# A change to a kernel

A Trainium2 kernel in raw Bass. Each change is traced through the code before it is run; then its result is given, and at the end why.

## The inputs

From the reference program:

~~~python
D_MODEL = 1024
BATCH = 1
SEQ = 256
DEPTH = 1
GRID_W = 64
CTX_LEN = 256
MLA_HEADS = 8
MLA_Q_RANK = 256
MLA_KV_RANK = 256
MLA_NOPE = 64
MLA_ROPE = 32
MLA_V = 64
MLA_SCALE = (MLA_NOPE + MLA_ROPE) ** -0.5
Q_BLOCK = 128
RET_HEADS = 4
RET_DK = 128
RET_DV = 128
RET_CHUNK = 128
D_FF = 2816
CONV_WIDTH = 3
ROPE_BASE = 10000.0
EPS = 1e-6
MLA_WIDTH = MLA_HEADS * MLA_V
RET_WIDTH = RET_HEADS * RET_DV
MIX_WIDTH = MLA_WIDTH + RET_WIDTH
IN_SIZES = (MLA_Q_RANK, MLA_KV_RANK, MLA_ROPE, RET_HEADS * RET_DK, RET_HEADS * RET_DK, RET_WIDTH, RET_WIDTH)
IN_SPLITS = tuple(int(v) for v in np.cumsum(IN_SIZES)[:-1])
IN_COLS = int(sum(IN_SIZES))
DEPTH_2 = 2
N_A_LAYERS = DEPTH_2 // 2
N_B_LAYERS = DEPTH_2 - N_A_LAYERS
CHUNK = 128
GMLP_WIDTH = 2 * D_MODEL
GMLP_GROUPS = 16
GMLP_GROUP_DIM = GMLP_WIDTH // GMLP_GROUPS
N_HEADS = 16
HEAD_DIM = D_MODEL // N_HEADS
FFN_HIDDEN = -(-8 * D_MODEL // (3 * 256)) * 256
_drawn_inputs = setup_inputs
def setup_inputs(seed=0):
    out = dict(first_inputs(seed))
    for name, value in second_inputs(seed + 1).items():
        if name != "x":
            out[name + "_2"] = value
    return out
def setup_inputs(seed=0):
    import zlib
    import numpy as np
    out = dict(_drawn_inputs(seed))
    spreads = {}
    factors = {'g_norm1': 8.0,
     'g_q': 8.0,
     'w_uq': 2.672,
     'g_kv': 8.0,
     'g_ret': 8.0,
     'g_norm2': 8.0,
     'conv_b': 8.0,
     'g_final': 2.728,
     'ada_b_2': 2.688,
     'pre_mix_g_2': 3.007,
     'post_ffn_g_2': 2.966,
     'a_b_in_2': 64.0,
     'a_ln_g_2': 56.347,
     'a_ln_b_2': 64.0,
     'kv_ada_b_2': 8.0,
     'kv_norm_g_2': 4.241,
     'k_norm_g_2': 8.0,
     'b_q_norm_g_2': 7.738,
     'post_mix_g_2': 5.688,
     'a_b_s_2': 7.993}
    for name, (base, spread) in spreads.items():
        noise = np.random.default_rng([zlib.crc32(name.encode()), seed]).standard_normal(out[name].shape)
        drawn = base * np.exp(spread * noise) if base else spread * noise
        out[name] = __import__('jax').numpy.asarray(drawn.astype(out[name].dtype))
    for name, factor in factors.items():
        out[name] = (out[name] * factor).astype(out[name].dtype)
    return out
~~~

## The kernel

This version passes the check below. Parts that the changes do not touch are left out, as marked.

~~~python
from contextlib import ExitStack
import numpy as np
import concourse.bass as bass
from concourse import mybir
ALU = mybir.AluOpType
ACT = mybir.ActivationFunctionType
AX = mybir.AxisListType
F32 = mybir.dt.float32
F32R = mybir.dt.float32r
P = 128
TOK = 256
NT = TOK // P
D = 1024
KD = D // P
# ... lines 15 to 18 left out
MLA_SCALE = QK ** -0.5
RH, RDK = 4, 128
FF = 2816
NFF = FF // P
# ... lines 23 to 25 left out
FH, FD = 16, 64
# ... lines 27 to 30 left out
HALF = 512
CONST_PARTS = [("ident", 128), ("ones", 128), ("tri", 128), ("neg", 128), ("cos_r", 128),
               ("sin_r", 128), ("cos_m", 32), ("sin_m", 32), ("diff", 512)]
CONST_AT = {}
# ... lines 35 to 67 left out
COL = {}
for _t, _rows in enumerate(VEC_TILES):
# ... lines 70 to 75 left out
CKV = 544
# ... lines 77 to 82 left out
U_UNIT = [GM_U + 2 * GM_ORDER.index(("u", b)) for b in range(4)]
O_UNIT = [GM_U + 2 * GM_ORDER.index(("o", b)) for b in range(4)]
# ... lines 85 to 90 left out
N_CTX, N_X, N_RET, N_FF0, N_MIX1, N_FF1, N_KV, N_MIX2, N_FOX, N_FF2 = range(10)
GROUPS = [
    ("first",),
    ("gate_shift", N_FF0), ("scale_gate", N_FF0),
    ("shift_scale", N_MIX1), ("gate_shift", N_FF1), ("scale_gate", N_FF1),
    ("shift_scale", N_KV),
    ("shift_scale", N_MIX2), ("gate_shift", N_FF2), ("scale_gate", N_FF2),
]
GATE_SLOT = {1: 0, 2: 1, 4: 0, 5: 1, 8: 0, 9: 1}
# ... lines 100 to 103 left out
def _spread(group, at):
    for k, u in enumerate(at):
        ADA_AFTER.setdefault(u, []).append(8 * group + k)
LOOP_GROUP = {0: 3, 1: 6}
# ... lines 108 to 114 left out
ADA_AFTER[127] = [79]
EXTRACT_AFTER = {7: 1}
EX_COLS = {"shift_scale": (0, 16), "gate_shift": (8, 16), "scale_gate": (0, 8)}
EX_BANKS = {1: (6, 7, 0), 2: (0, 2, 3), 3: (0, 0, 0), 4: (4, 2, 3), 5: (6, 2, 3), 6: (0, 0, 0), 7: (7, 7, 7),
            8: (5, 6, 7), 9: (0, 2, 3)}
TURN_BANKS = [(4, 5, 6, 7), (1, 2, 3, 0), (0, 1, 0, 1), (0, 1, 6, 7), (0, 1, 6, 7), (0, 1, 6, 7), (4, 5, 6, 7),
              (4, 5, 6, 7), (0, 1, 0, 1), (0, 1, 6, 7)]
HEADS_BANK = 4
GATE_BANK = (4, 6, 6, 6)
# ... lines 124 to 129 stand in the diff
SQ_N = [2, 2, 6, 0, 3, 3, 2, 0, 3, 2, 3, 2, 0, 0, 3, 2, 3]
SQ_BASE = [sum(SQ_N[:r]) for r in range(len(SQ_N) + 1)]
WHOLE = (R_C, R_RET, R_LN, R_KH, R_QH)
RT_N = [1 if r in WHOLE and r != R_RET else 2 for r in range(17)]
MS_STEP = {R_C: 1, R_RET: 2, R_LN: 4, R_KH: 5, R_QH: 6}
RT_N[R_FIN] = 1
RT_BASE = [sum(RT_N[:r]) for r in range(len(RT_N) + 1)]
RT_BASE[R_MIX1] = RT_BASE[R_FIN]
RT_BASE[R_FIN] = RT_BASE[R_MIX1] + 2
XN_N = [0, 2, 2, 3, 3, 3, 3, 0, 2, 3]
XN_BASE = [sum(XN_N[:n]) for n in range(len(XN_N) + 1)]
X_FF0, X_FIN, X_END, X_PM1, X_PF1, X_PM2, X_PF2 = (3 * i for i in range(7))
HALVED = {u: n + 1 for n, u in enumerate((17, 18, 50, 51, 74, 75, 107, 108, 128, 129))}
# ... lines 143 to 146 left out
def build(nc, a, out):
    ctx = ExitStack()
    with ctx:
# ... lines 150 to 165 left out
        hraw = sb("hraw", [P, 2, HALF])
        eps = sb("eps", [P, 1])
        eps_sq = sb("eps_sq", [P, 1])
        junk = hraw[:, :, :].rearrange("p a c -> p (a c)")
        cs = sb("cs", [P, 24])
        cs4 = sb("cs4", [P, KD, 4], F32R)
        cs0 = sb("cs0", [P, 4])
        modf = sb("modf", [P, 2, 16, 2])
        mod = sb("mod", [P, 10, 2, KD])
# ... lines 175 to 203 left out
        hh = in_h("hh", 0, [P, KD, TOK], F32R)
        hl = in_h("hl", 8, [P, KD, TOK], F32R)
# ... lines 206 to 208 left out
        for k, (place, kb) in enumerate(((in_h, 0), (in_h, 8), (in_r, 0), (in_r, 8), (in_r, 32), (in_r, 40))):
            mod1_w.append(place(f"mod1_w{k}", kb, [P, UNIT])[:, :])
        ch = in_r("ch", 0, [P, KD, TOK], F32R)
        cl = in_r("cl", 8, [P, KD, TOK], F32R)
# ... lines 213 to 220 left out
        rtmp = hraw[:, 0, :]
        rtmp_pool = hraw[:, 1, :]
# ... lines 223 to 253 left out
        hh2 = in_r("hh2", 16, [P, KD, TOK], F32R)
        hl2 = in_r("hl2", 24, [P, KD, TOK], F32R)
        wf_hi = in_r("wf_hi", 8, [P, KD * FH], F32R)
        wf_lo = in_r("wf_lo", 8.5, [P, KD * FH], F32R)
# ... lines 258 to 266 left out
        ps = ctx.enter_context(nc.psum_tensor("ps", [P, 8, HALF], F32))
        def const(name):
            at = CONST_AT[name]
            return con[:, at:at + dict(CONST_PARTS)[name]]
# ... lines 271 to 277 left out
        def column(name, first=0, k=0):
            at = COL[(name, first)] + k
            return col[:, at:at + 1]
        def columns(name, k, n, first=0):
            at = COL[(name, first)] + k
# ... lines 283 to 343 left out
        t_raw = sem("t_raw")
        t_hi = sem("t_hi")
        t_lo = sem("t_lo")
# ... lines 347 to 456 left out
        units.append(k_major(a["kv_w_2"], 0, KD, 2048, 2048 + FH))
# ... lines 458 to 467 left out
        for g in range(10):
            if g < 3:
                w, bias, c0 = a["w_ada"][0], a["b_ada"][0], g * 2048
            elif g < 6:
                w, bias, c0 = a["ada_w_2"][0], a["ada_b_2"][0], (g - 3) * 2048
            elif g == 6:
                w, bias, c0 = a["kv_ada_w_2"], a["kv_ada_b_2"], 0
            else:
                w, bias, c0 = a["ada_w_2"][1], a["ada_b_2"][1], (g - 7) * 2048
            ada.append((w[:, c0:c0 + 2048], bias[c0:c0 + 2048].rearrange("(r c) -> r c", r=1)))
# ... lines 478 to 480 left out
        def _(dve):
# ... lines 482 to 486 left out
            def lo_part(u, s, i=None):
                more = 0 if i is None else 4 * i
# ... lines 489 to 492 left out
            def ada_part(v):
                g, k = v // 8, v % 8
                dve.wait_ge(au_loaded[v % 2], 16 * (v // 2 - 2))
                at = (16 if g > 2 else 0) + k
# ... lines 497 to 500 left out
                nc.vector.scalar_tensor_tensor(acc[:, :], au[:, v % 2, :], cs[:, at:at + 1], acc[:, :],
# ... lines 502 to 506 left out
            def extract_columns(g):
# ... lines 508 to 511 left out
                gains = {N_FF0: ("g_norm2", 0), N_MIX1: ("pre_mix_g_2", 0), N_FF1: ("pre_ffn_g_2", 0),
                         N_KV: ("kv_norm_g_2", 0), N_MIX2: ("pre_mix_g_2", 8), N_FF2: ("pre_ffn_g_2", 8)}[n]
                gain = columns(gains[0], gains[1], KD)
                if kind == "shift_scale":
                    nc.vector.tensor_copy(mod[:, n, 1, :], ps[:, ba, 0:8])
                    nc.vector.scalar_tensor_tensor(mod[:, n, 0, :], ps[:, ba, 8:16], 1.0, gain, ALU.add,
                                                   ALU.mult).then_inc(ex_taken, 1)
                elif kind == "gate_shift":
                    nc.vector.tensor_copy(mod[:, n, 1, :], ps[:, ba, 0:8]).then_inc(ex_taken, 1)
                else:
                    nc.vector.scalar_tensor_tensor(mod[:, n, 0, :], ps[:, ba, 0:8], 1.0, gain, ALU.add,
                                                   ALU.mult).then_inc(ex_taken, 1)
            def extract_gate(g):
# ... lines 525 to 531 left out
                for h, bank in ((0, b0), (1, b1)):
                    dve.wait_ge(ex_done, e + 2 + h)
                    to = gate[:, GATE_SLOT[g], h * HALF:(h + 1) * HALF]
                    if g in POST_G:
                        ins = nc.vector.tensor_tensor(to, ps[:, bank, :], postg[:, h * HALF:(h + 1) * HALF], ALU.mult)
                    else:
                        ins = nc.vector.tensor_copy(to, ps[:, bank, :])
# ... lines 539 to 572 left out
            def rstd(r, scale, src=None):
                c0, c1 = R_AT[r], R_AT[r + 1]
                nc.vector.tensor_scalar(ms[:, c0:c1], ss[:, c0:c1] if src is None else src, scale, EPS, ALU.mult,
# ... lines 576 to 584 left out
            def normalise(r, t, parts):
                src = xn if r == R_MIX1 else x
                row_rstd(r, t)
                for i, cc in enumerate(parts):
                    nc.vector.tensor_scalar(xn[:, t, cc], src[:, t, cc], rs_of(r, t), None, ALU.mult)\
                        .then_inc(xn_ready, 1)
            whole, halves = (slice(0, D),), (slice(0, HALF), slice(HALF, D))
            def evac_low(n, lo, hi, pairs):
                for j in pairs:
                    k = 2 * j + 1
                    dve.wait_ge(turned, 4 * TURN_NO[n] + 2 * (j // 2) + 2)
                    dve.wait_ge(t_lo, 8 * n + max(k - 3, 0))
                    at = (j % 2) * TOK
                    nc.vector.tensor_scalar(hraw[:, 1, at:at + TOK], ps[:, TURN_BANKS[n][2 * (j // 2) + 1], at:at + TOK],
                                            mod[:, n, 0, k:k + 1], mod[:, n, 1, k:k + 1], ALU.mult, ALU.add)\
                        .then_inc(d_raw, 1)
# ... lines 601 to 606 stand in the diff
                b0 = bank + 2 * t + cc.start // HALF
                return ps[:, b0:b0 + (cc.stop - cc.start) // HALF, :].rearrange("p a c -> p (a c)")
            def residual(t, parts, slot, ready, bank):
                for i, cc in enumerate(parts):
                    dve.wait_ge(*ready[i])
                    link(nc.vector.tensor_tensor(xn[:, t, cc], acc_part(t, cc, bank), gate[:, slot, cc], ALU.mult))
                    nc.vector.tensor_tensor(x[:, t, cc], x[:, t, cc], xn[:, t, cc], ALU.add).then_inc(x_ready, 1)
            def normed_rows(place, last_unit, slot, r, x_base, bank=0):
                def product(t, cc):
# ... lines 616 to 636 left out
            nc.vector.memset(mod[:, N_RET, 0, 0:4], 1.0)
            nc.vector.memset(mod[:, N_RET, 1, :], 0.0)
            nc.vector.memset(mod[:, N_FOX, 0, :], 1.0)
            link(nc.vector.memset(mod[:, N_FOX, 1, :], 0.0))
# ... lines 641 to 643 left out
            def mod1_low(i, cc=slice(0, UNIT), done=0):
# ... lines 645 to 650 left out
            for t, rows in enumerate(VEC_ROWS):
# ... lines 652 to 654 left out
            nc.vector.tensor_copy(mod[:, N_RET, 0, 4:8], columns("g_ret", 0, 4))
# ... lines 656 to 663 left out
            mod1_low(4, slice(0, D))
            mod1_low(4, slice(D, UNIT), 1)
# ... lines 666 to 670 left out
            for j, n in ((0, N_X), (1, N_CTX)):
                nc.vector.tensor_copy(mod[:, n, 1, :], modf[:, 1, 0:8, j])
                ins = nc.vector.scalar_tensor_tensor(mod[:, n, 0, :], modf[:, 1, 8:16, j], 1.0,
                                                     columns("g_norm1", 0, KD), ALU.add, ALU.mult)
# ... lines 675 to 679 left out
            evac_low(N_X, hl, hh, range(4))
# ... lines 681 to 696 left out
            def rope_m(xv, t, h, first, buf):
# ... lines 698 to 784 left out
            def head_norms(g):
# ... lines 786 to 788 left out
                for t in range(NT):
# ... lines 790 to 795 left out
                    to = o[:, t, HALF + cc.start:HALF + cc.stop]
# ... lines 797 to 832 left out
            def conv(pp, c, i=None):
# ... lines 834 to 836 left out
                def tap(which, half):
                    k = COL[("conv_w", 0 if which == 0 else 88 * P)] + half * NFF + pp
                    w = col[:, bass.ds(k + more, 1)] if i is not None else col[:, k:k + 1]
                    if which == 0:
                        to, src = hu[:, c, half, 1:TOK], ps[:, bank, half * TOK:half * TOK + TOK - 1]
                    else:
                        to, src = hu[:, c, half, 0:TOK - 1], ps[:, bank, half * TOK + 1:half * TOK + TOK]
# ... lines 844 to 937 left out
            for b, (before, after) in enumerate((((), ()), ((64, 65), (66, 67)), ((68, 69), (70, 71)),
# ... lines 939 to 946 left out
                for q in range(2):
                    bias = bcast(bc[:, nb % 4, :].rearrange("p (g t) -> p g t", g=4)[:, 2 * q:2 * q + 2, :], 2, NT)
# ... lines 949 to 969 left out
            def mixer_low(j):
                at = (j % 2) * TOK
                for side in range(2):
                    k = 2 * j + side
                    dve.wait_ge(t_hi, 8 * N_MIX2 + k + 1)
                    nc.vector.tensor_tensor(hl2[:, k, :], hraw[:, side, at:at + TOK], hh2[:, k, :].bitcast(F32),
                                            ALU.subtract).then_inc(t_lo, 1)
# ... lines 977 to 1043 left out
            def scaled_queries(t):
                c = R_AT[R_QH] + t * FH
                to = qa[t][:, :, 0:FD]
# ... lines 1047 to 1080 left out
            def fox_half(half):
# ... lines 1082 to 1084 left out
                for t in range(NT):
                    sums = prec[:, 16 * half + t:16 * half + 16:2]
                    to = o_f[:, t, half * HALF:(half + 1) * HALF]
                    ins = nc.vector.tensor_tensor(to.rearrange("p (h c) -> p h c", h=8),
# ... lines 1089 to 1091 left out
            def fox_gated(half, t):
                cc = slice(half * HALF, (half + 1) * HALF)
# ... lines 1094 to 1096 left out
            for h in range(FH):
# ... lines 1098 to 1104 left out
                if h < 8:
                    first = 3 * (h // 2) + h % 2
                    for n in range(first, first + 1 + h % 2):
# ... lines 1108 to 1119 left out
                if h == 12:
                    evac_low(N_FOX, hl, hh, (0,))
            evac_low(N_FOX, hl, hh, (1,))
# ... lines 1123 to 1126 left out
            evac_low(N_FOX, hl, hh, (2,))
            take(WO + 2)
            evac_low(N_FOX, hl, hh, (3,))
# ... lines 1130 to 1132 left out
            next_rows(R_FF2, N_FF2, WO + 4, 9)
# ... lines 1134 to 1136 left out
        def _(act):
            def hi_part(u, i=None):
# ... lines 1139 to 1141 left out
                more = 0 if i is None else 4 * i
# ... lines 1143 to 1145 left out
                nc.scalar.activation(wh[:, s % 2, 0:n], raw[:, u % RAW, 0:n], ACT.Copy).then_inc(hi_done, 1)
            def front_high(u):
# ... lines 1148 to 1152 left out
                nc.scalar.activation(wh[:, s % 2, 0:D], raw[:, u % RAW, 0:D], ACT.Copy).then_inc(hi_first, 1)
                nc.scalar.activation(wh[:, s % 2, D:], raw[:, u % RAW, D:], ACT.Copy).then_inc(hi_done, 1)
            def front_first(u):
                act.wait_ge(raw_loaded[u % RAW], 32 * (u // RAW + 1))
                act.wait_ge(w_used, split_no(u) - 1)
                nc.scalar.activation(wh[:, split_no(u) % 2, 0:D], raw[:, u % RAW, 0:D], ACT.Copy).then_inc(hi_first, 1)
            def front_second(u):
                nc.scalar.activation(wh[:, split_no(u) % 2, D:], raw[:, u % RAW, D:], ACT.Copy).then_inc(hi_done, 1)
            def squares(r, pieces, sqj=junk, first=0):
                for j, src in enumerate(pieces, first):
# ... lines 1163 to 1167 left out
            def root(r, c0=None, c1=None, step=0):
                if c0 is None:
# ... lines 1170 to 1172 left out
            def row_root(r, t, split=False):
                c = R_AT[r]
                if not split:
                    act.wait_ge(sq_done, SQ_BASE[r] + t + 1)
                    nc.scalar.activation(rt[:, c + t:c + t + 1], ss[:, c + t:c + t + 1], ACT.Sqrt, scale=1.0 / D,
                                         bias=eps[:, :]).then_inc(rt_ready, 1)
                else:
                    act.wait_ge(sq_done, SQ_BASE[r] + 3)
                    act.wait_ge(beta_ready, links[0])
                    nc.scalar.activation(rt[:, c + 1:c + 2], ss[:, c + 2:c + 3], ACT.Sqrt, scale=1.0 / D,
                                         bias=rt[:, c + 2:c + 3]).then_inc(rt_ready, 1)
            def row_squares(r, t, src, ready):
                parts = (slice(0, D),) if t == 0 else (slice(0, HALF), slice(HALF, D))
                for i, cc in enumerate(parts):
                    act.wait_ge(*ready[i])
                    squares(r, [src(t, cc)], junk, t + i)
                    if t == 1 and i == 0:
                        c = R_AT[r]
                        act.wait_ge(sq_done, SQ_BASE[r] + 2)
                        nc.scalar.activation(rt[:, c + 2:c + 3], ss[:, c + 1:c + 2], ACT.Identity, scale=1.0 / D,
                                             bias=eps[:, :]).then_inc(beta_ready, 1)
# ... lines 1194 to 1206 left out
            def whole_squares(r, x_base):
                for t in range(NT):
                    act.wait_ge(x_ready, x_base + 2 * t + 1)
                    squares(r, [x_rows(t, slice(0, D))], junk, t)
                    row_root(r, t)
            def x_squares(r, x_base):
                row_squares(r, 0, x_rows, ((x_ready, x_base + 1),))
                row_squares(r, 1, x_rows, ((x_ready, x_base + 2), (x_ready, x_base + 3)))
            links = [0]
            used = [2]
            def root_table():
                nc.scalar.activation(credit[:, used[0]:used[0] + 1], ident[:, 0:1], ACT.Sqrt)
# ... lines 1219 to 1233 stand in the diff
                k = SPLIT[i]
                act.wait_ge(au_loaded[k] if k < 2 else mod1_loaded[k - 2], 16)
                held = [j for j in range(i) if SPLIT_SLOT[j] == SPLIT_SLOT[i]]
                if held:
                    act.wait_ge(mod1_used, CHUNK_ORDER.index(SPLIT[held[-1]]) + 1)
                for cc in parts:
                    nc.scalar.activation(wh[:, SPLIT_SLOT[i], cc], mod1_w[k][:, cc], ACT.Copy).then_inc(m_hi, 1)
            act.wait_ge(in_ident, 16)
            nc.scalar.activation(credit[:, 15:16], ident[:, 0:1], ACT.Silu)
# ... lines 1243 to 1245 left out
            nc.scalar.activation(cs4[:, :, 0:2], cs[:, 0:16].rearrange("p (j k) -> p k j", j=2), ACT.Copy)\
                .then_inc(cs_ready, 1)
            act.wait_ge(cs0_zero, 1)
            nc.scalar.activation(cs0[:, 0:2], cs[:, 0:16:8], ACT.Copy).then_inc(cs_ready, 1)
# ... lines 1250 to 1262 left out
            mod1_high(4, (slice(0, D), slice(D, UNIT)))
            act.wait_ge(mod1_used, CHUNK_ORDER.index(4) + 1)
            hi_part(0)
            for q in range(4):
                act.wait_ge(m1_sum, q + 1)
                nc.scalar.activation(m1[0:4, q * HALF:(q + 1) * HALF], ps[0:4, q, :], ACT.Copy).then_inc(m1_act, 1)
# ... lines 1269 to 1271 left out
            evac_high(N_X, hh, range(4))
            def take_evac(out_, src, fn=ACT.Copy):
# ... lines 1274 to 1286 left out
            def masks(h):
# ... lines 1288 to 1291 left out
                nc.scalar.activation(mask[:, h, 2:4, :], diff, ACT.Exp, scale=lg[:, 0, h:h + 1],
                                     bias=lg[:, 2, h:h + 1])
                nc.scalar.activation(mt[:, h % 2], diff, ACT.Exp, scale=lg[:, 1, 4 + h:5 + h],
                                     bias=lg[:, 2, 4 + h:5 + h]).then_inc(mask_exp, 1)
# ... lines 1296 to 1321 left out
            for kc in range(2):
                act.wait_ge(c_turned, 1)
                nc.scalar.activation(cqt[:, kc, :], ps[:, 2, kc * TOK:(kc + 1) * TOK], ACT.Copy,
                                     scale=column("g_q", 0, kc)).then_inc(ct_ready, 1)
            for kc in range(2):
                act.wait_ge(c_turned, 2 + kc)
                nc.scalar.activation(ckt[:, kc, :], ps[:, (1, 3)[kc], :], ACT.Copy,
                                     scale=column("g_kv", 0, kc)).then_inc(ct_ready, 1)
            for t in range(NT):
                for part, (h0, h1) in enumerate(((0, 5), (5, 8))):
                    act.wait_ge(q_proj, 2 * t + part + 1)
                    nc.scalar.activation(qk_st[:, t, h0:h1, :],
                                         ps[:, 4 + 2 * t + part, 0:(h1 - h0) * QK].rearrange("p (h c) -> p h c",
                                                                                              h=h1 - h0),
                                         ACT.Copy).then_inc(q_evac, 1)
            for q in range(4):
                act.wait_ge(q_turned, 2)
                nc.scalar.activation(qt_m[:, 2 * q:2 * q + 2, :],
                                     ps[0:QK, q, :].rearrange("p (h t) -> p h t", h=2), ACT.Copy,
                                     scale=MLA_SCALE).then_inc(qt_ready, 1)
            def turn_keys(t):
                for half in range(2):
                    act.wait_ge(k_turned, 2 * t + half + 1)
                    nc.scalar.activation(kt_m[:, 4 * half:4 * half + 4, t * P:(t + 1) * P],
                                         ps[0:QK, 2 * (t % 2) + half, :].rearrange("p (h c) -> p h c", h=4),
                                         ACT.Copy).then_inc(kt_ready, 1)
            for t in range(4):
                for half in range(2):
# ... lines 1350 to 1355 left out
                    nc.scalar.activation(qk_st[:, t % 2, 4 * half:4 * half + 4, 0:NOPE], src[:, :, 0:NOPE],
                                         ACT.Copy).then_inc(k_evac, 1)
# ... lines 1358 to 1360 left out
            def copy_probs(it):
# ... lines 1362 to 1364 left out
                nc.scalar.activation(prob_t[:, 1, :], ps[:, 7, :], ACT.Copy).then_inc(pt_act, 1)
            for it in range(2 * MLA_H):
# ... lines 1367 to 1369 left out
                nc.scalar.activation(prob[:, it % 2, :], ps[:, SCORE_BANKS[it % 4], :], ACT.Exp,
                                     bias=nmax[:, it:it + 1], accum_out=psumr[:, it:it + 1]).then_inc(p_ready, 1)
# ... lines 1372 to 1374 left out
            for q in range(6):
                act.wait_ge(r_turned, q + 1)
                if q < 2:
                    dst = rqt[:, 2 * q:2 * q + 2, :]
                    src = ps[:, 4 + q, :].rearrange("p (h t) -> p h t", h=2)
                    nc.scalar.activation(dst, src, ACT.Copy).then_inc(rt_evac, 1)
# ... lines 1381 to 1401 left out
            def ffn(f):
# ... lines 1403 to 1406 left out
                def up_wait(pp, i):
                    if pp % 2 == 0:
                        act.wait_ge(up_done, NBLK * f + pp // 2 + 1 + (0 if i is None else 2 * i))
                    else:
                        act.wait_ge(w_used, split_no(u0 + pp) + 1 + (0 if i is None else 4 * i))
                def first_step(pp, i=None):
                    more = 0 if i is None else 4 * i
                    c, bank = pp % 2, 4 + pp % 4
                    if f == 0:
                        up_wait(pp, i)
                        act.wait_ge(hid_pool, pp - 1 + CREDIT + more)
                        for half in range(2):
                            nc.scalar.activation(hu[:, c, half, :], ps[:, bank, half * TOK:(half + 1) * TOK],
                                                 ACT.Identity, scale=at_("conv_w", 0, 44 + half * NFF + pp, i),
                                                 bias=at_("conv_b", 0, half * NFF + pp, i)).then_inc(conv_base, 1)
# ... lines 1422 to 1430 left out
                def high_step(pp, i=None):
# ... lines 1432 to 1437 left out
                    nc.scalar.activation(dst, hid[:, pp % 2:pp % 2 + 1, :], ACT.Copy).then_inc(gh_done, 1)
# ... lines 1439 to 1460 left out
            def small(to, k, bias):
                act.wait_ge(sq_done, SQ_BASE[R_FIN] + k + 1)
                nc.scalar.activation(rt[:, c + to:c + to + 1], ss[:, c + k:c + k + 1], ACT.Identity, scale=EPS / D,
                                     bias=bias).then_inc(fin_eps, 1)
# ... lines 1465 to 1474 left out
            for t in range(NT):
# ... lines 1476 to 1479 left out
                nc.scalar.activation(rt[:, m + t:m + t + 1], ss[:, m + t:m + t + 1], ACT.Sqrt, scale=1.0 / D,
                                     bias=rt[:, c + 2 + t:c + 3 + t]).then_inc(rt_ready, 1)
            nc.scalar.activation(rt[:, c:c + 2], rt[:, c + 2:c + 4], ACT.Sqrt, scale=1.0 / EPS).then_inc(rt_ready, 1)
# ... lines 1483 to 1509 left out
            for b, (before, after) in enumerate((((), ()), ((64, 65), (66, 67)), ((68, 69), (70, 71)),
# ... lines 1511 to 1518 left out
                nc.scalar.activation(yh[:, b % 2], yr[:, :, :], ACT.Copy).then_inc(yh_ready, 1)
# ... lines 1520 to 1528 left out
            def mixer_high(j):
                at = (j % 2) * TOK
                for side, made in ((0, t_raw), (1, d_raw)):
                    k = 2 * j + side
                    act.wait_ge(turned, 4 * TURN_NO[N_MIX2] + 2 * (j // 2) + side + 1)
                    act.wait_ge(t_lo, 8 * N_MIX2 + max(k - 3, 0))
                    nc.scalar.activation(hraw[:, side, at:at + TOK],
                                         ps[:, TURN_BANKS[N_MIX2][2 * (j // 2) + side], at:at + TOK], ACT.Identity,
                                         scale=mod[:, N_MIX2, 0, k:k + 1], bias=mod[:, N_MIX2, 1, k:k + 1])\
                        .then_inc(made, 1)
                for side, made in ((0, t_raw), (1, d_raw)):
                    act.wait_ge(made, 4 * N_MIX2 + j + 1)
                    nc.scalar.activation(hh2[:, 2 * j + side, :], hraw[:, side, at:at + TOK], ACT.Copy)\
                        .then_inc(t_hi, 1)
# ... lines 1543 to 1560 left out
            nc.scalar.activation(f_rows[:, :], ps[0:FH, 4, 0:TOK], ACT.Copy).then_inc(f_copied, 1)
# ... lines 1562 to 1566 left out
            def turned_heads(to, base):
                for q in range(0, 8, 2):
                    act.wait_ge(f_turned, base + q + 1)
                    nc.scalar.activation(to[:, 2 * q:2 * q + 2, :],
                                         ps[0:FA, 4 + q % 4, :].rearrange("p (h t) -> p h t", h=2), ACT.Copy)\
                        .then_inc(act_step, 1)
            z, az, e1, mn, ln, ls = (fz[:, j] for j in range(6))
            for b in range(4):
# ... lines 1575 to 1584 left out
                for t in range(NT):
                    dst = q_st if b < 2 else sg
                    take_evac(dst[:, t, (b % 2) * HALF:(b % 2 + 1) * HALF], ps[:, 2 * (b % 2) + t, :],
                              ACT.Copy if b < 2 else ACT.Sigmoid)
                if b == 0:
                    act.wait_ge(f_pre, 1)
                    nc.scalar.activation(e1, az, ACT.Exp, scale=-1.0).then_inc(f_act, 1)
# ... lines 1592 to 1599 left out
            def output_high(c):
                u, cc = WO + 1, slice(c * HALF, (c + 1) * HALF)
# ... lines 1602 to 1604 left out
                ins = nc.scalar.activation(wh[:, split_no(u) % 2, cc], raw[:, u % RAW, cc], ACT.Copy)
                if c == 3:
                    ins.then_inc(hi_done, 1)
            def fox_copy(h):
# ... lines 1609 to 1611 left out
                nc.scalar.activation(prob_ft[:, 1, :], ps[:, 7, 0:384], ACT.Copy).then_inc(fpt_act, 1)
            for h in range(FH):
# ... lines 1614 to 1616 left out
                for t in range(NT):
                    lo_, hi_ = (0, P) if t == 0 else (P, 3 * P)
                    nc.scalar.activation(prob_f[:, h % 2, lo_:hi_], ps[:, fox_bank(h), lo_:hi_], ACT.Exp,
                                         bias=nmax[:, 2 * h + t:2 * h + t + 1],
# ... lines 1621 to 1625 left out
                if h == 13:
                    evac_high(N_FOX, hh, (0,))
            fox_copy(FH - 1)
            evac_high(N_FOX, hh, (1,))
            hi_part(WO + 2)
            evac_high(N_FOX, hh, (2, 3))
# ... lines 1632 to 1635 left out
            next_rows(R_FF2, X_PM2, N_FF2, WO + 5)
# ... lines 1637 to 1639 left out
        def _(pe):
            def three(to, lh, ll, rh, rl, start, stop):
                nc.tensor.matmul(to, lh, rh, start=start, stop=False, skip_group_check=True)
                nc.tensor.matmul(to, lh, rl, start=False, stop=False, skip_group_check=True)
                return nc.tensor.matmul(to, ll, rh, start=False, stop=stop, skip_group_check=True)
            def unit(u, cols, i=None):
# ... lines 1646 to 1648 left out
                else:
                    pe.wait_ge(lo_done, s + 1 + (0 if i is None else 4 * i))
# ... lines 1651 to 1653 left out
            def turn(n, src):
                for t in range(NT):
                    for b in range(4):
# ... lines 1657 to 1662 left out
                        if n == N_KV and b == 3:
                            pe.wait_ge(ex_taken, EX_BASE[8])
                        for q in range(2):
                            k = 4 * (b // 2) + b % 2 + 2 * q
                            at = q * TOK + t * P
                            ins = nc.tensor.transpose(ps[:, TURN_BANKS[n][b], at:at + P], src[:, t, k * P:(k + 1) * P],
# ... lines 1669 to 1671 left out
            def column_products(g, j0, j1):
                c0, c1 = EX_COLS[GROUPS[g][0]]
                for j in range(j0, min(j1, c1 - c0)):
                    c = c0 + j
                    ins = nc.tensor.matmul(ps[:, EX_BANKS[g][0], j:j + 1], acc[:, c * P:(c + 1) * P], ones[:, 0:1],
                                           start=True, stop=True, skip_group_check=True)
                    if c == c1 - 1:
                        ins.then_inc(ex_done, 1)
            def turn_heads_half(n, src, half):
                if half == 1:
                    pe.wait_ge(t_raw, 4 * n + 2)
                    pe.wait_ge(d_raw, 4 * n + 2)
                for t in range(NT):
                    if half == 1:
                        pe.wait_ge(xn_ready, XN_BASE[n] + 1 + t)
                    for b in (2 * half, 2 * half + 1):
                        for q in range(2):
                            k = 4 * half + b % 2 + 2 * q
                            at = q * TOK + t * P
                            ins = nc.tensor.transpose(ps[:, TURN_BANKS[n][b], at:at + P], src[:, t, k * P:(k + 1) * P],
                                                      ident)
                        if t == 1:
                            ins.then_inc(turned, 1)
            def rows_product(u, tiles, banks, cols, k0, nk, first, last, ready=None, group=None):
                w_hi, w_lo = unit(u, cols)
                if group is not None:
                    pe.wait_ge(acc_step, 8 * group)
                for kk in range(nk):
# ... lines 1700 to 1705 stand in the diff
                        ins = three(banks[j], hi[:, k, t * P:(t + 1) * P], lo[:, k, t * P:(t + 1) * P],
                                    w_hi[:, kk, :], w_lo[:, kk, :], first and kk == 0, last and kk == nk - 1)
                        if group is not None and (kk, j) != (nk - 1, len(tiles) - 1):
                            n = kk * len(tiles) + j
                            column_products(group, 2 * n, 2 * n + 2)
                ins.then_inc(w_used, 1)
            def acc_product(u, hi, lo, k0, first, last, ready=None, group=None, bank=0):
                w_hi, w_lo = unit(u, D)
                if group is not None:
                    pe.wait_ge(acc_step, 8 * group)
                for kk in range(2):
                    if ready is not None:
                        pe.wait_ge(t_lo, ready + k0 + kk + 1)
                    for t in range(NT):
                        for cb in range(2):
                            cc = slice(cb * HALF, (cb + 1) * HALF)
                            tt = slice(t * P, (t + 1) * P)
                            ins = three(ps[:, bank + 2 * t + cb, :], hi[:, k0 + kk, tt], lo[:, k0 + kk, tt],
                                        w_hi[:, kk, cc], w_lo[:, kk, cc], first and kk == 0, last and kk == 1)
                            if group is not None and (kk, t, cb) != (1, 1, 1):
                                n = 4 * kk + 2 * t + cb
                                column_products(group, 3 * n, 3 * n + 3)
                ins.then_inc(w_used, 1)
            def last_product(u, hi, lo, k0, bank=0):
                w_hi, w_lo = unit(u, D)
                for t in range(NT):
                    for cb in range(2):
                        cc = slice(cb * HALF, (cb + 1) * HALF)
                        tt = slice(t * P, (t + 1) * P)
                        for kk in range(2):
                            ins = three(ps[:, bank + 2 * t + cb, :], hi[:, k0 + kk, tt], lo[:, k0 + kk, tt],
                                        w_hi[:, kk, cc], w_lo[:, kk, cc], False, kk == 1)
# ... lines 1738 to 1763 left out
            for k in CHUNK_ORDER:
                if k in SPLIT:
# ... lines 1766 to 1768 left out
                    for q in range(4):
                        pe.wait_ge(m_lo, i + 1 + (q // 2 if k == KD - 1 else 0))
                        qc = slice(q * HALF, (q + 1) * HALF)
                        nc.tensor.matmul(ps[0:4, q, :], cs4[:, k, :], wh[:, slot, qc], start=False, stop=False,
                                         skip_group_check=True)
                        ins = nc.tensor.matmul(ps[0:2, q, :], cs4[:, k, 0:2], wl[:, slot, qc], start=False,
                                               stop=k == KD - 1, skip_group_check=True)
                        if k == KD - 1:
                            ins.then_inc(m1_sum, 1)
                else:
                    pe.wait_ge(au_loaded[k] if k < 2 else mod1_loaded[k - 2], 16)
                    for q in range(4):
                        qc = slice(q * HALF, (q + 1) * HALF)
                        if k == 0:
                            ins = nc.tensor.matmul(ps[0:4, q, :], cs0[:, :], mod1_w[k][:, qc], start=True, stop=False,
                                                   skip_group_check=True)
                        else:
                            ins = nc.tensor.matmul(ps[0:2, q, :], cs[:, k:k + 9:8], mod1_w[k][:, qc], start=False,
                                                   stop=False, skip_group_check=True)
                if k < KD - 1:
                    ins.then_inc(mod1_used, 1)
                if k == 3:
                    pe.wait_ge(in_rows, 16 * (sum(len(r) for r in VEC_TILES) - FIRST_ROWS))
                    for t, n in enumerate(VEC_ROWS):
# ... lines 1793 to 1803 left out
            lat = [(hh, hl, t) for t in range(NT)]
            con_ = [(ch, cl, t) for t in range(NT)]
            def latent_part(u, tiles):
                w_hi, w_lo = unit(u, CKV)
                k0 = 3 * u
                for kk in range(min(3, KD - k0)):
                    k = k0 + kk
                    first, last = k == 0, k == KD - 1
                    pe.wait_ge(t_lo, 8 * (N_X if tiles is lat else N_CTX) + k + 1)
                    for hi, lo, t in tiles:
                        tt = slice(t * P, (t + 1) * P)
                        if tiles is lat:
                            three(ps[:, (6, 1)[t], 0:256], hi[:, k, tt], lo[:, k, tt], w_hi[:, kk, 0:256],
                                  w_lo[:, kk, 0:256], first, last)
                        bank = (7, 2)[t] if tiles is lat else 4 + t
                        ins = three(ps[:, bank, 0:CKV - 256], hi[:, k, tt], lo[:, k, tt], w_hi[:, kk, 256:],
                                    w_lo[:, kk, 256:], first, last)
                if tiles is lat:
                    ins.then_inc(w_used, 1)
            for n in (N_CTX, N_X):
                pe.wait_ge(t_raw, 4 * n + 2)
# ... lines 1825 to 1832 left out
            for u, tiles, banks, freed in ((3, lat + con_, (0, 3, 6, 7), 3), (5, lat + con_, (1, 2, 4, 5), 10),
# ... lines 1834 to 1837 left out
                for h in range(2):
# ... lines 1839 to 1841 left out
                    rows_product(u + h, tiles, [ps[:, b, :] for b in banks], 512, 4 * h, 4, h == 0, h == 1, None,
# ... lines 1843 to 1847 left out
            for n, (bank, tiles) in enumerate(((2, (0, 1)), (1, (2, 3, 4, 5)), (3, (2, 3, 4, 5)))):
                if n == 2:
                    pe.wait_ge(evac, EVACS)
                for q in range(4):
                    if n == 0:
                        j, kc = tiles[q % 2], q // 2
                    else:
                        j, kc = tiles[q], n - 1
# ... lines 1856 to 1860 left out
            for t in range(NT):
                for part, (c0, c1) in enumerate(((0, 5 * QK), (5 * QK, 8 * QK))):
# ... lines 1863 to 1868 left out
            def turn_queries(t):
                pe.wait_ge(q_roped, t + 1)
                for h in range(MLA_H):
                    at = (h % 2) * TOK + t * P
                    ins = nc.tensor.transpose(ps[0:QK, h // 2, at:at + P], qk_st[:, t, h, :], ident)
# ... lines 1874 to 1945 left out
            for h, bank in enumerate((6, 7, 2, 3)):
# ... lines 1947 to 1975 left out
                retained(h)
            for j in range(3):
                if j == 1:
                    turn_heads_half(N_RET, o, 1)
                acc_product(W_OUT + j, hh, hl, 2 * j, j == 0, False, 8 * N_RET, None, HEADS_BANK)
            pe.wait_ge(t_lo, 8 * N_RET + 8)
            last_product(W_OUT + 3, hh, hl, 6, HEADS_BANK)
            def first_up(f, u, h):
                w_hi, w_lo = unit(u, 512)
                for kk in range(4):
# ... lines 1986 to 1997 stand in the diff
            def up_unit(f, u, b_in, h, i=None, group=None):
                more = 0 if i is None else 4 * i
                w_hi, w_lo = unit(u, 512, i)
                if group is not None:
                    pe.wait_ge(acc_step, 8 * group)
                for c in range(2):
                    pp = 2 * b_in + c
                    if h == 0:
                        if f == 0:
# ... lines 2007 to 2009 left out
                    for s in range(2):
                        to = ps[:, 4 + pp % 4, s * TOK:(s + 1) * TOK]
                        for kk in range(4):
                            k = 4 * h + kk
                            cc = slice(s * 256 + c * P, s * 256 + (c + 1) * P)
                            wh_, wl_ = w_hi[:, kk, cc], w_lo[:, kk, cc]
                            ins = three(to, wh_, wl_, hh[:, k, :], hl[:, k, :], h == 0 and s == 0 and kk == 0,
                                        h == 1 and kk == 3)
                            if group is not None and (c, s) != (1, 1):
                                n = 8 * c + 4 * s + kk
                                column_products(group, 4 * n // 3, 4 * (n + 1) // 3)
# ... lines 2021 to 2026 left out
            def ffn(f):
# ... lines 2028 to 2034 left out
                for b in range(9, NBLK):
                    for h in range(2):
                        group = LOOP_GROUP[f] if f in LOOP_GROUP and (b, h) == (9, 0) else None
                        up_unit(f, u0 + 2 * b + h, b, h, None, group)
# ... lines 2039 to 2050 left out
                turn(n, xn)
            extract_then_turn(2, N_FF0)
            ffn(0)
            extract_columns(4)
            pe.wait_ge(x_ready, X_FIN + 3)
            extract_gate(4)
            pe.wait_ge(ex_taken, EX_BASE[4] + 1)
            turn(N_MIX1, xn)
            for b in range(4):
                if b >= 2:
# ... lines 2061 to 2067 stand in the diff
                for j in range(4):
                    ins = nc.tensor.transpose(ps[:, q, j * P:(j + 1) * P], wsr[:, 4 * q + j, :], ident)
                ins.then_inc(ws_turned, 1)
            def partners(b):
                pe.wait_ge(v_added, 6 if b == 0 else 8)
                if b >= 2:
                    pe.wait_ge(ub_ready, 4 * b)
                for h in range(2):
                    w_hi, w_lo = unit(U_UNIT[b] + h, 512)
                    for c in range(4):
                        for kk in range(4):
                            k = 4 * h + kk
                            ins = three(ps[:, GATE_BANK[b] + c // 2, (c % 2) * TOK:(c % 2 + 1) * TOK],
                                        w_hi[:, kk, c * P:(c + 1) * P], w_lo[:, kk, c * P:(c + 1) * P],
                                        hh[:, k, :], hl[:, k, :], h == 0 and c % 2 == 0 and kk == 0,
# ... lines 2083 to 2097 left out
            def output_part(b):
                pe.wait_ge(yl_ready, b + 1)
                for j in range(2):
# ... lines 2101 to 2103 left out
                    w_hi, w_lo = unit(O_UNIT[b] + j, D)
                    for kk in range(2):
                        for t in range(NT):
                            for cb in range(2):
                                cc, tt = slice(cb * HALF, (cb + 1) * HALF), slice(t * P, (t + 1) * P)
                                kq = 2 * j + kk
                                ins = three(ps[:, 2 * t + cb, :], yh[:, b % 2, kq, tt], yl[:, b % 2, kq, tt],
                                            w_hi[:, kk, cc], w_lo[:, kk, cc], b == 0 and kq == 0, b == 3 and kq == 3)
# ... lines 2112 to 2119 left out
                    output_part(b - 1)
            extract_then_turn(5, N_FF1)
            ffn(1)
            extract_columns(7)
            turn(N_KV, xn)
            for b in range(4):
                if b == 2:
                    pe.wait_ge(evac, EVACS + 2)
                elif b == 3:
# ... lines 2129 to 2135 stand in the diff
            for k in range(KD):
                ins = three(ps[0:FH, 4, 0:TOK], w_hi[:, k, :], w_lo[:, k, :], hh[:, k, :], hl[:, k, :], k == 0,
                            k == KD - 1)
            ins.then_inc(f_done, 1)
            def queries_gates(b, hs=range(2)):
                pe.wait_ge(evac, EVACS + 6 + 2 * b)
                for h in hs:
                    rows_product(QG + 2 * b + h, [(hh2, hl2, t) for t in range(NT)],
                                 [ps[:, 2 * (b % 2) + t, :] for t in range(2)], 512, 4 * h, 4, h == 0, h == 1,
# ... lines 2145 to 2179 left out
            def fox_scores(h):
# ... lines 2181 to 2191 left out
                nc.tensor.matmul(ps[:, bank, 0:P], qt_f[:, h, 0:P], kt_f[:, h, 0:P], start=True, stop=False,
                                 skip_group_check=True)
                nc.tensor.matmul(ps[:, bank, P:3 * P], qt_f[:, h, P:2 * P], kt_f[:, h, :], start=False, stop=False,
                                 skip_group_check=True)
                own = ps[:, bank, :].rearrange("p (a c) -> p a c", a=2)[:, :, 0:P]
                nc.tensor.matmul(own, ident_r[:, :], bcast(neg_r[:, :], 1, 2), start=False, stop=True,
                                 skip_group_check=True).then_inc(fs_done, 1)
# ... lines 2199 to 2208 left out
            def fox_values(h):
                pe.wait_ge(fpt_act if h % 2 else fpt_ready, h // 2 + 1)
                cc = slice((h % 8) * FD, (h % 8 + 1) * FD)
                vv = slice(h * FD, (h + 1) * FD)
# ... lines 2213 to 2231 left out
            for j in range(3):
                if j == 1:
                    turn_heads_half(N_FOX, o_f, 1)
                acc_product(WO + j, hh, hl, 2 * j, j == 0, False, 8 * N_FOX, None, HEADS_BANK)
            pe.wait_ge(t_lo, 8 * N_FOX + 8)
            last_product(WO + 3, hh, hl, 6, HEADS_BANK)
            extract_then_turn(9, N_FF2)
            ffn(2)
        @block.gpsimd
        def _(pool):
# ... lines 2242 to 2288 left out
            def rope_r(src, first):
                for t in range(NT):
# ... lines 2291 to 2299 left out
                    pool.wait_ge(ret_roped, first + t + 1)
# ... lines 2301 to 2306 left out
            pool.wait_ge(t_lo, 8 * N_FF0 + 8)
# ... lines 2308 to 2332 left out
            pool.wait_ge(xn_ready, XN_BASE[N_MIX1] + 3)
# ... lines 2334 to 2344 left out
            pool.wait_ge(t_lo, 8 * N_FF1 + 8)
# ... lines 2346 to 2349 left out
            pool.wait_ge(xn_ready, XN_BASE[N_KV] + 3)
# ... lines 2351 to 2480 left out
~~~

## The check

Each version is built for the chip and then run in the instruction-level simulator with its race detector on. The run must end, and the outputs must be finite and agree with the reference within bounds. A version can fail by a data race, a semaphore race, a deadlock, NaN or inf, wrong values, a read of memory that it has not written, or a refusal by the build. The simulator fills memory that was never written with NaN and refuses most reads of bytes that still belong to an earlier tile.

## Change 1, to the kernel above

~~~diff
--- before.py
+++ after.py
@@ -124,6 +124,7 @@
 SPATIAL_BANK = 4
 TURN_NO = [n - (n >= N_MIX2) for n in range(10)]
 CREDIT = 4
+DIRECT_HIGH = (N_FF0, N_MIX1, N_FF1, N_KV, N_FF2)
 R_CTX, R_X, R_C, R_RET, R_FF0, R_FIN, R_MIX1, R_LN, R_PM1, R_FF1, R_PF1, R_KV, R_KH, R_QH, R_PM2, R_FF2, R_PF2 = range(17)
 R_W = [2, 2, 6, 8, 4, 4, 4, 2, 4, 4, 4, 4, 32, 32, 4, 4, 4]
 R_AT = [sum(R_W[:r]) for r in range(len(R_W) + 1)]
@@ -601,6 +602,8 @@
                     for side in range(2):
                         kk = 2 * j + side
                         dve.wait_ge(t_hi, 8 * n + kk + 1)
+                        if kk == 0 and n in DIRECT_HIGH:
+                            dve.wait_ge(t_raw, 4 * n + 1)
                         nc.vector.tensor_tensor(lo[:, kk, :], hraw[:, side, at:at + TOK], hi[:, kk, :].bitcast(F32),
                                                 ALU.subtract).then_inc(t_lo, 1)
             def acc_part(t, cc, bank):
@@ -1219,15 +1222,20 @@
                 used[0] += 1
             def evac_high(n, hi, pairs):
                 for j in pairs:
+                    direct = j == 0 and n in DIRECT_HIGH
                     k = 2 * j
                     act.wait_ge(turned, 4 * TURN_NO[n] + 2 * (j // 2) + 1)
                     act.wait_ge(t_lo, 8 * n + max(k - 3, 0))
                     at = (j % 2) * TOK
-                    nc.scalar.activation(hraw[:, 0, at:at + TOK], ps[:, TURN_BANKS[n][2 * (j // 2)], at:at + TOK],
-                                         ACT.Identity, scale=mod[:, n, 0, k:k + 1], bias=mod[:, n, 1, k:k + 1])\
-                        .then_inc(t_raw, 1)
-                    act.wait_ge(t_raw, 4 * n + j + 1)
-                    nc.scalar.activation(hi[:, k, :], hraw[:, 0, at:at + TOK], ACT.Copy).then_inc(t_hi, 1)
+                    turned_k = ps[:, TURN_BANKS[n][2 * (j // 2)], at:at + TOK]
+                    if direct:
+                        nc.scalar.activation(hi[:, k, :], turned_k, ACT.Identity, scale=mod[:, n, 0, k:k + 1],
+                                             bias=mod[:, n, 1, k:k + 1]).then_inc(t_hi, 1)
+                    nc.scalar.activation(hraw[:, 0, at:at + TOK], turned_k, ACT.Identity, scale=mod[:, n, 0, k:k + 1],
+                                         bias=mod[:, n, 1, k:k + 1]).then_inc(t_raw, 1)
+                    if not direct:
+                        act.wait_ge(t_raw, 4 * n + j + 1)
+                        nc.scalar.activation(hi[:, k, :], hraw[:, 0, at:at + TOK], ACT.Copy).then_inc(t_hi, 1)
                     act.wait_ge(d_raw, 4 * n + j + 1)
                     nc.scalar.activation(hi[:, k + 1, :], hraw[:, 1, at:at + TOK], ACT.Copy).then_inc(t_hi, 1)
             def mod1_high(i, parts=(slice(0, UNIT),)):
@@ -1700,6 +1708,18 @@
                     k = k0 + kk
                     if kk == 2 and u in HALVED:
                         pe.wait_ge(lo_done, split_no(u) + 1)
+                    if ready is not None and group is None:
+                        pe.wait_ge(t_hi, ready + k + 1)
+                        for j, (hi, lo, t) in enumerate(tiles):
+                            nc.tensor.matmul(banks[j], hi[:, k, t * P:(t + 1) * P], w_hi[:, kk, :],
+                                             start=first and kk == 0, stop=False, skip_group_check=True)
+                            nc.tensor.matmul(banks[j], hi[:, k, t * P:(t + 1) * P], w_lo[:, kk, :], start=False,
+                                             stop=False, skip_group_check=True)
+                        pe.wait_ge(t_lo, ready + k + 1)
+                        for j, (hi, lo, t) in enumerate(tiles):
+                            ins = nc.tensor.matmul(banks[j], lo[:, k, t * P:(t + 1) * P], w_hi[:, kk, :], start=False,
+                                                   stop=last and kk == nk - 1, skip_group_check=True)
+                        continue
                     if ready is not None:
                         pe.wait_ge(t_lo, ready + k + 1)
                     for j, (hi, lo, t) in enumerate(tiles):
@@ -1986,12 +2006,23 @@
                     k = 4 * h + kk
                     if kk == 2:
                         pe.wait_ge(lo_done, split_no(u) + 1)
-                    pe.wait_ge(t_lo, 8 * (N_FF0, N_FF1, N_FF2)[f] + k + 1)
+                    operand = 8 * (N_FF0, N_FF1, N_FF2)[f] + k + 1
+                    pe.wait_ge(t_hi, operand)
                     for c in range(2):
                         for s in range(2):
+                            to = ps[:, 4 + c, s * TOK:(s + 1) * TOK]
                             cc = slice(s * 256 + c * P, s * 256 + (c + 1) * P)
-                            ins = three(ps[:, 4 + c, s * TOK:(s + 1) * TOK], w_hi[:, kk, cc], w_lo[:, kk, cc],
-                                        hh[:, k, :], hl[:, k, :], k == 0 and s == 0, k == KD - 1)
+                            nc.tensor.matmul(to, w_hi[:, kk, cc], hh[:, k, :], start=k == 0 and s == 0, stop=False,
+                                             skip_group_check=True)
+                            nc.tensor.matmul(to, w_lo[:, kk, cc], hh[:, k, :], start=False, stop=False,
+                                             skip_group_check=True)
+                    pe.wait_ge(t_lo, operand)
+                    for c in range(2):
+                        for s in range(2):
+                            to = ps[:, 4 + c, s * TOK:(s + 1) * TOK]
+                            cc = slice(s * 256 + c * P, s * 256 + (c + 1) * P)
+                            ins = nc.tensor.matmul(to, w_hi[:, kk, cc], hl[:, k, :], start=False, stop=k == KD - 1,
+                                                   skip_group_check=True)
                         if k == KD - 1 and c == 0:
                             ins.then_inc(up_done, 1)
                 ins.then_inc(w_used, 1)
@@ -2061,7 +2092,7 @@
                     pe.wait_ge(v_added, 2 * (b - 2) + 2)
                 for h in range(2):
                     rows_product(GM_V + 2 * b + h, lat, [ps[:, 4 + 2 * (b % 2) + t, :] for t in range(2)], 512,
-                                 4 * h, 4, h == 0, h == 1, 8 * N_MIX1)
+                                 4 * h, 4, h == 0, h == 1, 8 * N_MIX1 if b == 0 else None)
             pe.wait_ge(ws_loaded, 16)
             pe.wait_ge(ex_taken, EX_BASE[5])
             for q in range(4):
@@ -2129,7 +2160,7 @@
                     pe.wait_ge(evac, EVACS + 4)
                 for h in range(2):
                     rows_product(KV + 2 * b + h, lat, [ps[:, 2 * (b % 2) + t, :] for t in range(2)], 512,
-                                 4 * h, 4, h == 0, h == 1, 8 * N_KV)
+                                 4 * h, 4, h == 0, h == 1, 8 * N_KV if b == 0 else None)
             pe.wait_ge(t_raw, 4 * N_MIX2 + 2)
             pe.wait_ge(wf_done, 1)
             w_hi, w_lo = (w[:, :].rearrange("p (k c) -> p k c", c=FH) for w in (wf_hi, wf_lo))
~~~

### Trace

1. The hunks in order.
- H1: a new tuple `DIRECT_HIGH` holds N_FF0=3, N_MIX1=4, N_FF1=5, N_KV=6, N_FF2=9.
- H2: `evac_low` gains a DVE wait on `t_raw` at kk 0.
- H3: for pair 0, `evac_high` writes `hi[:, 0, :]` straight from PSUM, then `hraw[:, 0, 0:256]`.
- H4: `rows_product` gets a split path with a `t_hi` wait before the hi matmuls and a `t_lo` wait before the lo ones.
- H5: `first_up` is split the same way on banks 4 and 5.
- H6 and H7: `ready` becomes None for b>0 in the GM_V and KV products.

2. H3, counts for n=3, j=0. ACT waits for `turned` and for `t_lo` >= 24. The direct write raises `t_hi` to 25, and the hraw write raises `t_raw` to 13. ACT then waits for `d_raw` >= 13, and the copy of `hi[:, 1, :]` gives `t_hi` 26. For j=1, hraw raises `t_raw` to 14, the wait `4 * n + j + 1` = 14 is met, and `t_hi` goes to 27, then 28. For j=3 the totals are `t_raw` 16 and `t_hi` 32. Each pair still gives one raw and two high increments, so totals for later n are unchanged.

3. Does DVE read hraw before it is written? The old `t_hi` 25 implied that hraw was complete; now it comes first. For kk 0, DVE also waits `t_raw` >= `4 * n + 1` = 13, which only the pair-0 raw write reaches. For kk 1, hraw[:, 1] is DVE's own write, and `t_hi` 26 is raised only after ACT waited on `d_raw` 13. For kk 2, `t_hi` 27 follows ACT's wait on `t_raw` 14. All reads are ordered. N_RET, N_FOX and N_X are outside the tuple on both sides, and N_MIX2 uses `mixer_high`.

4. Could hraw be overwritten too early? Its half for j=0 is rewritten at j=2, where k=4 and the wait is `t_lo` >= 8n+1, after DVE's subtraction. The ACT reader that used to stand between is gone for j=0. `junk` aliases hraw, but its squares are ACT writes whose results feed `xn`, hence the turn. That order is untouched.

5. Is the hi value the same? Both forms compute scale·x+bias in fp32 from the same operands. Storing to F32R directly, or storing to F32 and then copying, gives the same rounded number, and DVE subtracts that stored hi from the full value. ScalarE may read PSUM and write SBUF; Identity with [P,1] scale and bias is the form already used for hraw.

6. Can the turn bank be freed while one of ACT's two reads is pending? `t_raw` is on the second read, and ScalarE is a strict FIFO by the Trainium skill's tensor-engine page. The early signal is `t_hi` 8n+1, newly waited on by PE. What PE may write after it is therefore the question for steps 7 to 9.

7. `first_up` writes banks 4 and 5. `TURN_BANKS` for n=3, 5, 9 is (0, 1, 6, 7), so the ACT and DVE reads of the turn lie in other banks. Earlier contents of 4 and 5: for f=0 and f=2 these are the `HEADS_BANK` = 4 accumulators, whose residual read precedes `xn`, and the transposes consume `xn`. For f=1, they are GATE and SPATIAL banks, consumed before the output products that feed x. Starting before `t_lo` therefore exposes no older reader there. The bank numbers of extraction 5 are (6, 2, 3), and those of 2 and 9 are (0, 2, 3); none is 4 or 5.

8. GM_V, b=0: banks 4 and 5 against turn banks (0, 1, 6, 7). Extraction 4 uses bank 4 for its columns, but `pe.wait_ge(ex_taken, EX_BASE[4] + 1)` stands before `turn(N_MIX1, xn)`, after DVE's copy of it. For b=1, banks 6 and 7 are turn banks. PE waited on `t_lo` 8n+8 = 40 at b=0, h=1, kk=3, which follows every evacuation of them.

9. KV, b=0: banks 0 and 1 against turn banks (4, 5, 6, 7). The FFN accumulators there are read by the residual before `xn`. Group 6 had bank 0 during the loop, before the down products' final accumulation. At b=1, banks 2 and 3 are not turn banks. The N_MIX2 evacuation still reads 4 to 7, outside all KV banks 0 to 3.

10. Accumulation flags in H5. At k=0, c=0, s=0 the first matmul has start True, clearing bank 4 once. s=1 has start False and overwrites on clear bits. c=1 does the same in bank 5. The later lo matmuls all have start False and add. By the Trainium skill's PSUM page a second start in the bank would have dropped half a sum; there is none. At k=7 the last lo matmul carries stop. H4: each `banks[j]` is a whole bank, and start occurs only on the first hi·w_hi at kk 0 of h=0. Three products are made per tile: hi·w_hi, hi·w_lo, lo·w_hi, as in `three`.

11. Signals in H5: the `if k == KD - 1 and c == 0` sits in the c loop after s, so `ins` is the lo matmul of s=1, c=0. It increments `up_done` once per call with k=7. Earlier matmuls of that bank complete in program order. `w_used` sits on the final lo matmul of c=1. In H4, `continue` skips only the old body, whose column products need a group, which is None here; `ins` is set before `w_used`.

12. Weight halves: the `lo_done` wait at kk==2 stands before both new paths, so w_lo and w_hi for kk 2 and 3 are ready. The body of `unit` is partly left out, but its call is unchanged.

13. H6 and H7: for b=1..3 `ready` is None and the old loop runs with no operand wait. PE passed `t_hi` and `t_lo` 8n+8 at b=0 in its own stream, and hh and hl are next rewritten only after a later signal by PE. No order is lost.

14. The `queries_gates` call has its last arguments left out. If it takes the split path, `mixer_high` raises `t_hi` in order k=2j, 2j+1 from 56, so the wait 56+k+1 matches. Its b=0 banks 0 and 1 differ from 4 to 7.

15. Is there a cycle? PE needs `t_hi`, ACT needs `d_raw` and `t_lo`, DVE needs `turned`, `t_hi` and `t_raw`. ACT issues `t_raw` right after `t_hi`, with no wait between. For k=4, `t_lo` 8n+1 needs DVE's subtraction for kk 0, and the `t_hi` and `t_raw` that it waits for were issued by ACT at j=0. Neither depends on the PE products, so nothing loops.

16. Weighing: no fault was found in the printed lines. The riskiest new access is DVE's read of hraw[:, 0] after the now earlier `t_hi`, closed by `dve.wait_ge(t_raw, 4 * n + 1)`. Next is PE's early start, closed by the disjoint banks. The forecast is that the version passes.

Verdict before the run: it passes the check (chance of passing: 88 in 100).

### Result

The version passed the check. It also gave the right result on a Trainium2 chip.

## Why change 1 passed

A near version deadlocked:

~~~text
DeadlockException: Deadlock detected!
simulate(): machine quiescent with 9 timeline(s) still parked — deadlock:
  Core 0: DVE waits for PE, PE waits for DVE.
  The program has branches, so an instruction said to be still to come may never run.
  Core 0: DVE is stuck at I-1560 (TensorTensor, kernel.py:537): ex_done (Sem138) is 17 and must be >= 18. PE I-8584 (Matmult, kernel.py:1684) would add 1, but comes 487 instructions after I-7981, where PE is stuck; 2 more instructions would add to it.
[cut]
~~~

From that version to this one:

~~~diff
--- before.py
+++ after.py
@@ -1709,5 +1709,5 @@
                     if kk == 2 and u in HALVED:
                         pe.wait_ge(lo_done, split_no(u) + 1)
-                    if ready is not None:
+                    if ready is not None and group is None:
                         pe.wait_ge(t_hi, ready + k + 1)
                         for j, (hi, lo, t) in enumerate(tiles):
@@ -1721,4 +1721,6 @@
                                                    stop=last and kk == nk - 1, skip_group_check=True)
                         continue
+                    if ready is not None:
+                        pe.wait_ge(t_lo, ready + k + 1)
                     for j, (hi, lo, t) in enumerate(tiles):
                         ins = three(banks[j], hi[:, k, t * P:(t + 1) * P], lo[:, k, t * P:(t + 1) * P],
~~~

The easiest place to break was the split path in `rows_product`. It ends in `continue`, so it jumps over `column_products(group, 2 * n, 2 * n + 2)`. That call makes an extraction group's column matmuls, and the last of them signals `ex_done`. The guard `if ready is not None and group is None:` keeps calls with a group on the old loop, now with its own `t_lo` wait.

The near version split whenever `ready` was set. Its DVE stopped at I-1560, a TensorTensor (by line, the `postg` multiply in `extract_gate`), with `ex_done` 17 against 18. The next adder, PE I-8584, is a `column_products` matmul lying 487 instructions beyond where PE stood.

The printed waits and group kinds suggest one signal for columns and two for gates, giving 15 signals before group 8. Its gate waits are then 17 and 18, so one missing column signal leaves exactly 17. The skipped call is therefore likely group 8's in `queries_gates`, whose last arguments are not printed. PE's own wait is cut from the message.

The early `t_hi` is safe for hraw because DVE adds `dve.wait_ge(t_raw, 4 * n + 1)`. Removing that line was not run. The rule comes from the code: every counted signal must still be issued.

The trace in hindsight. The forecast was right. Step 11 decided it: `continue` skips column products only where the group is None, which is what separates this version from the deadlocked one. Step 14 rested on left-out arguments ("If it takes the split path"); the near run makes it likely that a `queries_gates` call carries a group and so stays on the old loop here. Step 12 rested on the partly unseen `unit`, and steps 7 to 9 partly on unseen waits before the accumulators are reused. The clean run settles those doubts for this version. Step 16 ranked the hraw read as riskiest and did not name the group guard, the place the near version broke.

To carry over. When a new branch with `continue` is put in front of a loop body, list every call and signal in the skipped body, such as `column_products` and its `ex_done`, and check that the branch condition excludes every caller that needs them.
